# A change to a kernel

A Trainium2 kernel in raw Bass. Each change is traced through the code before it is run; then its result is given, and at the end why.

## The inputs

From the reference program:

~~~python
D_MODEL = 1024
BATCH = 1
SEQ = 2048
DEPTH = 2
N_A_LAYERS = DEPTH // 2
N_B_LAYERS = DEPTH - N_A_LAYERS
ALPHA = (2.0 * DEPTH) ** 0.25
BETA = (8.0 * DEPTH) ** -0.25
LN_EPS = 1e-5
A_HEADS = 4
A_DQK = D_MODEL // 8
A_DV = D_MODEL // 4
A_CHUNK = 64
A_PROJ = 2 * A_HEADS * A_DQK + 2 * A_HEADS * A_DV + 2 * A_HEADS
A_NORM_EPS = 1e-6
B_WINDOWS = (128, 512, 2048)
B_DILATIONS = (1, 4, 16)
B_GROUPS = 3
B_HEADS = 8
B_HEAD_DIM = 64
B_WIDTH = B_HEADS * B_HEAD_DIM
ROPE_THETA = 10000.0
MOE_GROUPS = 4
MOE_EXPERTS_PER_GROUP = 8
MOE_EXPERTS = MOE_GROUPS * MOE_EXPERTS_PER_GROUP
MOE_TOPK = 2
MOE_HIDDEN = D_MODEL // 4
MOE_BLOCK = 128
kernel_name = "yoco_mlstm_dilated_hmoe_deepnorm_adaln"
_drawn_inputs = setup_inputs
def setup_inputs(seed: int = 0) -> dict:
    key = jax.random.key(seed)
    ks = jax.random.split(key, 24)
    f32 = jnp.float32
    d = D_MODEL
    nrm = lambda k, shp: jax.random.normal(k, shp, f32)
    x = nrm(ks[0], (BATCH, SEQ, d))
    c = nrm(ks[1], (BATCH, d))
    offs = jax.random.randint(ks[2], (BATCH, 1), 0, 1024, dtype=jnp.int32)
    positions = (offs + jnp.arange(SEQ, dtype=jnp.int32)[None, :]).astype(jnp.int32)
    ada_w = nrm(ks[3], (DEPTH, d, 6 * d)) * (0.1 * d ** -0.5)
    ada_b = nrm(ks[4], (DEPTH, 6 * d)) * 0.01
    ln_g = 1.0 + 0.02 * nrm(ks[5], (DEPTH, 2, d))
    ln_b = 0.02 * nrm(ks[6], (DEPTH, 2, d))
    a_w_in = nrm(ks[7], (N_A_LAYERS, d, A_PROJ)) * d ** -0.5
    i_bias = 0.1 * nrm(ks[8], (N_A_LAYERS, A_HEADS))
    f_bias = jnp.linspace(3.0, 6.0, A_HEADS, dtype=f32)[None, :] + 0.1 * nrm(ks[9], (N_A_LAYERS, A_HEADS))
    a_b_gate = jnp.concatenate([i_bias, f_bias], axis=-1)
    a_norm_g = 1.0 + 0.02 * nrm(ks[10], (N_A_LAYERS, A_HEADS * A_DV))
    a_w_out = nrm(ks[11], (N_A_LAYERS, A_HEADS * A_DV, d)) * ((A_HEADS * A_DV) ** -0.5 * BETA)
    b_w_kv = nrm(ks[12], (d, 2 * B_GROUPS * B_WIDTH)) * d ** -0.5
    b_w_q = nrm(ks[13], (N_B_LAYERS, d, B_GROUPS * B_WIDTH)) * d ** -0.5
    b_w_o = nrm(ks[14], (N_B_LAYERS, B_WIDTH, d)) * (B_WIDTH ** -0.5 * BETA)
    moe_w_r1 = nrm(ks[15], (DEPTH, d, MOE_GROUPS)) * d ** -0.5
    moe_b_r1 = 0.01 * nrm(ks[16], (DEPTH, MOE_GROUPS))
    moe_w_r2 = nrm(ks[17], (DEPTH, d, MOE_EXPERTS)) * d ** -0.5
    moe_b_r2 = 0.01 * nrm(ks[18], (DEPTH, MOE_EXPERTS))
    moe_w_gate = nrm(ks[19], (DEPTH, MOE_EXPERTS, d, MOE_HIDDEN)) * d ** -0.5
    moe_w_up = nrm(ks[20], (DEPTH, MOE_EXPERTS, d, MOE_HIDDEN)) * d ** -0.5
    moe_w_down = nrm(ks[21], (DEPTH, MOE_EXPERTS, MOE_HIDDEN, d)) * (MOE_HIDDEN ** -0.5 * BETA)
    return {"x": x, "c": c, "positions": positions, "ada_w": ada_w, "ada_b": ada_b,
            "ln_g": ln_g, "ln_b": ln_b, "a_w_in": a_w_in, "a_b_gate": a_b_gate, "a_norm_g": a_norm_g,
            "a_w_out": a_w_out, "b_w_kv": b_w_kv, "b_w_q": b_w_q, "b_w_o": b_w_o,
            "moe_w_r1": moe_w_r1, "moe_b_r1": moe_b_r1, "moe_w_r2": moe_w_r2, "moe_b_r2": moe_b_r2,
            "moe_w_gate": moe_w_gate, "moe_w_up": moe_w_up, "moe_w_down": moe_w_down}
def setup_inputs(seed=0):
    import zlib
    import numpy as np
    out = dict(_drawn_inputs(seed))
    spreads = {}
    factors = {'ada_b': 3.64, 'a_norm_g': 18.5, 'moe_b_r1': 8.0, 'moe_b_r2': 6.613}
    for name, (base, spread) in spreads.items():
        noise = np.random.default_rng([zlib.crc32(name.encode()), seed]).standard_normal(out[name].shape)
        drawn = base * np.exp(spread * noise) if base else spread * noise
        out[name] = __import__('jax').numpy.asarray(drawn.astype(out[name].dtype))
    for name, factor in factors.items():
        out[name] = (out[name] * factor).astype(out[name].dtype)
    return out
~~~

## The kernel

This version passes the check below. Parts that the changes do not touch are left out, as marked.

~~~python
from contextlib import ExitStack
import numpy as np
import concourse.bass as bass
from concourse import mybir
F32 = mybir.dt.float32
F32R = mybir.dt.float32r
I32 = mybir.dt.int32
U32 = mybir.dt.uint32
ALU = mybir.AluOpType
ACT = mybir.ActivationFunctionType
AX_X = mybir.AxisListType.X
ds = bass.ds
P = 128
D = 1024
S = 2048
DEPTH = 2
NT = S // P
KD = D // P
ALPHA = (2.0 * DEPTH) ** 0.25
LN_EPS = 1e-5
AH, DQK, DV = 4, D // 8, D // 4
# ... lines 22 to 26 left out
G, BH, DH = 3, 8, 64
BW = BH * DH
# ... lines 29 to 33 left out
NE = MG * ME
# ... lines 35 to 39 left out
CH = 512
# ... lines 41 to 62 left out
def settle(eng, waited):
    eng.sem_inc(waited, 1)
def wait_from(eng, sem, count):
    if not (isinstance(count, int) and count <= 0):
        eng.wait_ge(sem, count)
# ... lines 68 to 71 left out
    def step(i, parity, whole):
        for stage, lead in stages:
            if whole or 0 <= i + lead < NT:
                stage(i + lead, (parity + lead) % 2)
# ... lines 76 to 83 left out
    def __init__(self, nc, name):
        self.nc, self.name, self.stack, self.sems = nc, name, ExitStack(), []
    def sb(self, name, shape, dtype=F32):
        return self.stack.enter_context(self.nc.sbuf_tensor(f"{self.name}_{name}", shape, dtype))
    def ps(self, name, shape, dtype=F32):
        return self.stack.enter_context(self.nc.psum_tensor(f"{self.name}_{name}", shape, dtype))
    def sem(self, name):
        s = self.stack.enter_context(self.nc.semaphore(f"{self.name}_{name}"))
        self.sems.append(s.num)
        return s
# ... lines 94 to 105 left out
class RopeTables:
    def __init__(self, nc, d, ph):
        HH = DH // 2
# ... lines 109 to 115 left out
    def load(self, sp):
        d = self.d
        sp.dma_start(self.pos[:, :], d["positions"].rearrange("b (c p) -> p (b c)", p=P), allow_slow_non_contiguous=True).then_inc(self.p_in, 16)
        sp.dma_start(self.freq[:, :], d["consts"][:, C_FREQ:C_FREQ + DH // 2]).then_inc(self.p_in, 16)
    def finish(self, sp):
        sp.wait_ge(self.cs_ready, 1)
        sp.dma_start(self.d["cs"], self.cs[:, :, :, :].rearrange("p a c e -> p (a c e)")).then_inc(self.cs_stored, 16)
        sp.wait_ge(self.cs_stored, 16)
    def sines(self, act):
        act.wait_ge(self.r_ready, 1)
        self.nc.scalar.activation(self.cs[:, :, :, :], self.turns[:, :, :, :], ACT.Sin).then_inc(self.cs_ready, 1)
    def angles(self, dve):
# ... lines 128 to 146 left out
        dve.drain()
        lim = 3.1415925
# ... lines 149 to 155 stand in the diff
        cond = ph.sb("cond", [P, KD])
        ones = ph.sb("ones", [P, 1])
        w = ph.sb("w", [P, WB, KD, CH])
        b = ph.sb("b", [1, WB, CH])
        part = ph.sb("part", [P, 2, CH])
        row = ph.sb("row", [1, 2, CH])
        acc = [ph.ps(f"acc{j}", [P, CH]) for j in range(2)]
        c_in, cond_ready, part_ready = ph.sem("c_in"), ph.sem("cond_ready"), ph.sem("part_ready")
        w_in = [ph.sem(f"w_in{j}") for j in range(WB)]
# ... lines 165 to 180 stand in the diff
                    sp.dma_start(w[:, j, :, :], w_dram[:, :, ds(n * CH, CH)]).then_inc(w_in[j], 16)
# ... lines 182 to 193 stand in the diff
                    act.dma_start(d["mod"][0:1, ds(n * CH, CH)], row[:, j % 2, :]).then_inc(stored[j % 2], 16)
                chunks(act, step)
                for j in range(2):
                    act.wait_ge(stored[j], 16 * NCH // 2 + 16)
            @block.tensor
            def _(pe):
                pe.wait_ge(cond_ready, 1)
                def step(n, j):
                    pe.wait_ge(w_in[j], (n - j) * (32 // WB) + 32)
                    pe.wait_ge(row_ready, n + (WB - 1))
# ... lines 204 to 206 left out
                    pe.wait_ge(part_ready, n + 2)
                    nc.tensor.matmul(out, ones[:, :], part[:, j % 2, :], start=False, stop=True).then_inc(acc_ready, 1)
                chunks(pe, step)
            @block.vector
            def _(dve):
                for j in range(2):
# ... lines 213 to 219 stand in the diff
                    for k in range(KP, KD):
                        last, out = k == KD - 1, part[:, j % 2, :]
                        if k == KP:
                            ins = nc.vector.tensor_scalar(out, w[:, j, k, :], cond[:, k:k + 1], None, ALU.mult)
                        else:
                            ins = nc.vector.scalar_tensor_tensor(out, w[:, j, k, :], cond[:, k:k + 1], out, ALU.mult, ALU.add)
                        if last:
                            ins.then_inc(part_ready, 1)
                        else:
                            dve.drain()
                    dve.wait_ge(acc_ready, n + 1)
                    dve.wait_ge(stored[j % 2], 8 * (n - j % 2) + 16)
                    nc.vector.tensor_tensor(row[:, j % 2, :], acc[j % 2][0:1, :], b[:, j, :], ALU.add).then_inc(row_ready, 1)
# ... lines 233 to 235 left out
        eng.dma_start(cols[:, j, :], d["mod"][l, kind * D:(kind + 1) * D].rearrange("(p k) -> p k", k=KD)).then_inc(sem, 16)
class FirstWeights:
    WK, NPF = 2, KD // 2
    def __init__(self, nc):
        self.w = nc.sbuf_tensor("first_w", [P, self.NPF, self.WK, CH], F32).__enter__()
        self.w_in = [nc.semaphore(f"first_w_in{n}").__enter__() for n in range(self.NPF)]
    def load(self, sp, w_dram, col0):
        rows = w_dram.rearrange("(p k) n -> p k n", k=KD)
        for n in range(self.NPF):
            sp.dma_start(self.w[:, n, :, :], rows[:, n * self.WK:(n + 1) * self.WK, col0:col0 + CH]).then_inc(self.w_in[n], 16)
    def wait(self, eng, n, first):
        eng.wait_ge(self.w_in[n % self.NPF], 16 * (first + n // self.NPF + 1))
def project_qk(nc, d, fw):
    NM = S // MACRO
    NGT = 2 * AH
    WC = 2 * QK + NGT
    RING = AH
    with Phase(nc, "pqk") as ph:
        wst = ph.sb("wst", [P, KD, WC - QK])
        ws = ph.sb("ws", [P, 2, KD, WC], F32R)
        bias = ph.sb("bias", [NGT, 1])
        full = ph.sb("full", [P, KD, MACRO])
        hT = ph.sb("hT", [P, 2, 2, KD, MACRO], F32R)
        out = ph.sb("out", [P, 2 * AH, MACRO])
# ... lines 260 to 265 stand in the diff
        WK = 2
        NP = KD // WK
        wk_in = [ph.sem(f"wk_in{g}") for g in range(NP)]
        h_in, hi_ready, lo_ready = ph.sem("h_in"), ph.sem("hi_ready"), ph.sem("lo_ready")
        w_dram = d["a_w_in"][0].rearrange("(p k) n -> p k n", k=KD)
        def macros(eng, step):
# ... lines 272 to 276 left out
        with nc.Block() as block:
            @block.sync
            def _(sp):
                for g, k in enumerate(range(0, KD, WK)):
# ... lines 281 to 286 stand in the diff
                    tok = ds(m * MACRO, MACRO)
                    sp.wait_ge(q_ev, AH * m + AH)
                    settle(sp, waited)
                    sp.dma_start(d["qkT"][0:AH, :, tok].rearrange("h p t -> p h t"), out[:, 0:AH, :]).then_inc(st_q, 16)
                    sp.wait_ge(k_ev, AH * m + AH)
                    settle(sp, waited)
                    sp.dma_start(d["qkT"][AH:2 * AH, :, tok].rearrange("h p t -> p h t"), out[:, AH:2 * AH, :]).then_inc(st_k, 16)
                    sp.wait_ge(g_ev, m + 1)
# ... lines 295 to 300 stand in the diff
            def _(pe):
                def product(out_bank, cols, j, pieces=None):
                    for k in range(KD):
                        if pieces is not None and k % WK == 0:
                            pe.wait_ge(wlo_ready, pieces + k // WK + 1)
# ... lines 306 to 321 left out
            def _(act):
# ... lines 323 to 326 left out
                def load(m):
                    act.dma_start(full[:, :, :], d["hT"][:, :, ds(m * MACRO, MACRO)].rearrange("k p t -> p k t")).then_inc(h_in, 16)
                load(0)
                for g in range(NP):
                    fw.wait(act, g, 4)
                    rows = slice(g * WK, (g + 1) * WK)
                    nc.scalar.activation(ws[:, 0, rows, 0:QK], fw.w[:, g, :, :], ACT.Copy).then_inc(whi_ready, 1)
                rows_hi(0, 0)
                for g in range(NP):
                    act.wait_ge(wk_in[g], 32)
                    rows = slice(g * WK, (g + 1) * WK)
                    nc.scalar.activation(ws[:, 0, rows, QK:WC], wst[:, rows, :], ACT.Copy).then_inc(whi_ready, 1)
                def step(m, j):
                    if not (isinstance(m, int) and m == NM - 1):
                        act.wait_ge(lo_ready, m + 1)
# ... lines 342 to 347 stand in the diff
                            wait_from(act, st_q, 16 * m)
                        nc.scalar.activation(out[:, h, :], mm[h][:, :], ACT.Copy).then_inc(q_ev, 1)
                macros(act, step)
            @block.vector
            def _(dve):
                def weights_lo(cut, before):
                    for g in range(NP):
                        dve.wait_ge(whi_ready, before + g + 1)
                        rows = slice(g * WK, (g + 1) * WK)
                        raw = wst[:, rows, :] if before else fw.w[:, g, :, :]
                        nc.vector.tensor_tensor(ws[:, 1, rows, cut], raw, ws[:, 0, rows, cut], ALU.subtract).then_inc(wlo_ready, 1)
                def rows_lo(m, j):
                    dve.wait_ge(hi_ready, m + 1)
                    nc.vector.tensor_tensor(hT[:, j, 1, :, :], full[:, :, :], hT[:, j, 0, :, :], ALU.subtract).then_inc(lo_ready, 1)
# ... lines 362 to 365 left out
                def step(m, j):
# ... lines 367 to 372 left out
                        nc.vector.tensor_scalar(out[:, AH + h, :], mm[h][:, :], DQK ** -0.5, None, ALU.mult).then_inc(k_ev, 1)
# ... lines 374 to 379 stand in the diff
def gate_rows(nc, d):
    with Phase(nc, "gr") as ph:
# ... lines 382 to 398 left out
        g_in, c_in, out_done = ph.sem("g_in"), ph.sem("c_in"), ph.sem("out_done")
# ... lines 400 to 475 left out
def mlstm(nc, d, mw):
    with Phase(nc, "ml") as ph:
# ... lines 478 to 480 left out
        og = ph.sb("og", [P, 2, D])
# ... lines 482 to 486 left out
        dk = ph.sb("dk", [P, 2, 2, AH])
# ... lines 488 to 494 stand in the diff
        sc = ph.sb("sc", [P, 2, AH, P])
# ... lines 496 to 501 left out
        ht = ph.sb("ht", [P, 2, AH, DV])
# ... lines 503 to 506 left out
        bN = [ph.ps(f"bN{i}", [P, 2, DV]) for i in range(2)]
        bU = [ph.ps(f"bU{i}", [P, 2, DV]) for i in range(2)]
        c_in, k_ready = ph.sem("c_in"), ph.sem("k_ready")
        qk_in = [ph.sem(f"qk_in{j}") for j in range(2)]
        v_in = [ph.sem(f"v_in{j}") for j in range(2)]
        og_in = [ph.sem(f"og_in{j}") for j in range(2)]
# ... lines 513 to 519 stand in the diff
            def _(sp):
                def load_qk(c, j):
                    wait_from(sp, sc_ready, c - 1)
                    settle(sp, waited)
                    tok = ds(c * P, P)
                    sp.dma_start(q[:, j, :, :], d["qkT"][0:AH, :, tok].rearrange("h p t -> p h t")).then_inc(qk_in[j], 16)
                    sp.dma_start(kT[:, j, :, :], d["qkT"][AH:2 * AH, :, tok].rearrange("h p t -> p h t")).then_inc(qk_in[j], 16)
                def load_v(c, j):
                    wait_from(sp, upd_ready, c - 1)
                    settle(sp, waited)
                    sp.dma_start(v[:, j, :, :].rearrange("p h e -> p (h e)"), d["vo"][ds(c * P, P), 0:D]).then_inc(v_in[j], 16)
                def load_og(c, j):
                    wait_from(sp, y_ready, c - 1)
                    settle(sp, waited)
                    sp.dma_start(og[:, j, :], d["vo"][ds(c * P, P), D:2 * D]).then_inc(og_in[j], 16)
                def store(c, j):
                    sp.wait_ge(y_ready, c + 1)
                    settle(sp, waited)
                    sp.dma_start(d["y"][ds(c * P, P), :], y[:, j, :]).then_inc(stored[j], 16)
                sp.dma_start(rowbm[:, :], d["rowbm"]).then_inc(c_in, 16)
                sp.dma_start(colq[:, :, :, :].rearrange("p c q h -> p (c q h)"), d["colq"]).then_inc(c_in, 16)
                sp.dma_start(decay[:, :, :, :].rearrange("p a h c -> p (a h c)"), d["decay"]).then_inc(c_in, 16)
# ... lines 542 to 548 stand in the diff
                skewed(sp, [(load_v, 2), (load_qk, 3), (load_og, 0), (load_later, 0), (store, -2)])
                for j in range(2):
# ... lines 551 to 557 stand in the diff
                    wait_from(pe, iw_ready, c)
                    wait_from(pe, kw_ready, c)
                    pe.wait_ge(qk_in[j], 16 * (c - j) + 32)
                    for h in range(AH):
                        ins = nc.tensor.matmul(bR[:, h, :], sel[:, h, :], rowbm[:, ds(c * P, P)], start=True, stop=True)
# ... lines 563 to 567 left out
                def numerators(c, j):
# ... lines 569 to 572 left out
                    wait_from(pe, ht_ready, c)
# ... lines 574 to 578 left out
                    for h in range(AH):
                        ins = nc.tensor.matmul(bD[:, AH + h:AH + h + 1], kw[:, j, h, :], ones[:, :], start=True, stop=True)
                    ins.then_inc(num_ready, 1)
                    for h in range(AH):
                        ins = nc.tensor.matmul(bU[h // 2][:, h % 2, :], kw[:, j, h, :], v[:, j, h, :], start=True, stop=True)
                    ins.then_inc(upd_ready, 1)
# ... lines 585 to 591 stand in the diff
                    wait_from(act, sc_ready, c)
                    for h in range(AH):
# ... lines 594 to 602 left out
                def root(c, j):
                    act.wait_ge(v_ready, c + 1)
# ... lines 605 to 611 stand in the diff
                skewed(act, [(weights, 1), (own_weights, 1), (divide, 0), (root, -1)])
            @block.vector
            def _(dve):
                nc.vector.memset(C[:, :, :], 0.0)
# ... lines 616 to 622 stand in the diff
                        ins = nc.vector.scalar_tensor_tensor(C[:, h, :], C[:, h, :], dk[:, j, 1, h:h + 1], bU[h // 2][:, h % 2, :], ALU.mult, ALU.add)
                    ins.then_inc(state_ready, 1)
                def columns(c, j):
                    wait_from(dve, state_ready, c - 1)
                    nc.vector.tensor_copy(cq[:, j, :, :], colq[:, ds(c, 1), :, :])
# ... lines 628 to 657 left out
                def normalise(c, j):
# ... lines 659 to 661 left out
                    for h in range(AH):
                        ins = nc.vector.tensor_scalar(ht[:, j, h, :], ht[:, j, h, :], mv[:, j, h, 0:1], std[:, j, 2, h:h + 1], ALU.subtract, ALU.mult)
# ... lines 664 to 680 stand in the diff
        for stage, lead in stages:
            if 0 <= i + lead < NT:
                stage(i + lead, (i + lead) % 2)
class MixerWeights:
    def __init__(self, nc, stack, l):
        self.l, self.K = l, KD if l == 0 else BW // P
        self.w = stack.enter_context(nc.sbuf_tensor(f"mw{l}_w", [P, self.K, D], F32))
# ... lines 688 to 698 stand in the diff
        pool.wait_ge(self.gain_in, 16)
        nc.gpsimd.tensor_scalar(self.gain[:, :], self.gain[:, :], 1.0, None, ALU.add)
        pool.drain()
        for n, (rows, cut) in enumerate(self.pieces):
            pool.wait_ge(self.w_in[n], 16)
            part = self.w[:, rows, cut]
            nc.gpsimd.tensor_tensor(part, part, self.gain[:, cut].rearrange("p (o n) -> p o n", o=1).to_broadcast([P, 2, CH]), ALU.mult).then_inc(self.wg_ready, 1)
def after_mixer(nc, d, l, mw):
    K = KD if l == 0 else BW // P
    W = K * P
    TB = 4
    with Phase(nc, f"am{l}") as ph:
        w, gain, w_in, gain_in, wg_ready, pieces = mw.w, mw.gain, mw.w_in, mw.gain_in, mw.wg_ready, mw.pieces
        ws = ph.sb("ws", [P, 2, K, D], F32R)
        wr = ph.sb("wr", [P, KD, NR])
        br = ph.sb("br", [1, NR])
        ones = ph.sb("ones", [1, P])
# ... lines 716 to 728 left out
        if l:
# ... lines 730 to 734 left out
            og = ph.sb("og", [P, 2, BW])
# ... lines 736 to 738 left out
        acc = [[ph.ps(f"acc{j}{i}", [P, CH]) for i in range(2)] for j in range(2)]
# ... lines 740 to 745 left out
        y_ready, e_in, e_ready, coef_ready, og2_ready, o_used = (ph.sem(s) for s in ("y_ready", "e_in", "e_ready", "coef_ready", "og2_ready", "o_used"))
# ... lines 747 to 752 left out
        with nc.Block() as block:
# ... lines 754 to 838 left out
            def _(act):
# ... lines 840 to 844 left out
                act.dma_start(norm[:, 0, :], d["ln_g"][l, 0:1, :].to_broadcast([P, D])).then_inc(norm_in, 16)
                act.dma_start(norm[:, 1, :], d["ln_b"][l, 0:1, :].to_broadcast([P, D])).then_inc(norm_in, 16)
                def weights_hi(some):
                    for n in some:
                        rows, cut = pieces[n]
# ... lines 850 to 857 stand in the diff
                def branch_weights(c, j):
                    if c % TB == 0:
                        act.wait_ge(e_in, c // TB + 1)
                        part = coef[:, c // TB % 2, :, :, :]
                        nc.scalar.activation(part, part, ACT.Exp).then_inc(e_ready, 1)
                def third_branch(c, j):
                    q, r = c // TB, c % TB
                    act.wait_ge(coef_ready, q + 1)
                    if c >= 2:
                        act.wait_ge(y_ready, c - 1)
                    for h in range(BH):
                        ins = nc.scalar.activation(og2[:, j, h * DH:(h + 1) * DH], o[:, q % 2, r, 2, h * (DH + 2):h * (DH + 2) + DH], ACT.Copy,
                                                   scale=coef[:, q % 2, r, 2, h:h + 1])
# ... lines 871 to 894 left out
            def _(dve):
                v = nc.vector
                v.memset(ones[:, :], 1.0).then_inc(ones_ready, 1)
# ... lines 898 to 900 left out
                def weights_lo(some):
# ... lines 902 to 908 stand in the diff
                def branch_maxima(c, j):
# ... lines 910 to 921 left out
                def branch_coefs(c, j):
# ... lines 923 to 926 left out
                    part = coef[:, q % 2, :, :, :]
# ... lines 928 to 1006 left out
        before = ph.sb("before", [P, P])
        ones = ph.sb("ones", [P, P])
        tokf = ph.sb("tokf", [P, NT])
        rows = ph.sb("rows", [P, P])
# ... lines 1011 to 1045 left out
        rank, total = ph.ps("rank", [P, NT, NE]), ph.ps("total", [P, NT, NE])
# ... lines 1047 to 1068 left out
            def _(act):
                act.wait_ge(e_in, 1)
                nc.scalar.activation(eg[:, :, :], eg[:, :, :], ACT.Exp).then_inc(e_out, 1)
                act.wait_ge(d_in, 1)
                nc.scalar.activation(ex[:, :], dif[:, :], ACT.Exp).then_inc(d_out, 1)
            @block.tensor
            def _(pe):
                pe.wait_ge(both_ready, 1)
                nc.tensor.matmul(rank[:, :, :], before[:, :], both[:, :, :], start=True, stop=True)
                nc.tensor.matmul(total[:, :, :], ones[:, :], both[:, :, :], start=True, stop=True).then_inc(rank_ready, 1)
                for n in range(2 * NT):
                    pe.wait_ge(hot_ready, n + 1)
                    ins = nc.tensor.matmul(slot[:, :, :], ohr[:, n, :], ohb[:, n, :, :], start=(n == 0), stop=(n == 2 * NT - 1))
                ins.then_inc(slot_acc, 1)
# ... lines 1083 to 1181 left out
def experts(nc, d, l):
    JH = HID // P
    with Phase(nc, f"ex{l}") as ph:
# ... lines 1185 to 1193 left out
        WB = 4
# ... lines 1195 to 1204 left out
        acc = [ph.ps(f"acc{i}", [P, CH]) for i in range(2)]
# ... lines 1206 to 1209 left out
        w_in = ph.sem("w_in")
        gu_in = [ph.sem(f"gu_in{j}") for j in range(WB)]
        wd_in, stored = ([ph.sem(f"{n}{j}") for j in range(2)] for n in ("wd_in", "stored"))
        whi_ready, wlo_ready = ph.sem("whi_ready"), ph.sem("wlo_ready")
        x_in = d["pool_dma"](f"ex{l}")
        views = [d[n][l].rearrange("e (p k) n -> e p k n", p=P) for n in ("moe_w_gate", "moe_w_up", "moe_w_down")]
        with nc.Block() as block:
# ... lines 1217 to 1246 left out
                def step(b, j):
                    if not (isinstance(b, int) and b < 2):
                        pool.wait_ge(htp_ready, b - 1)
                    nc.gpsimd.tensor_copy(tokb[:, j:j + 1], tok[:, ds(b, 1)])
                    pool.drain()
                    nc.gpsimd.indirect_dma_start(out=xg[:, j, :], out_offset=None, in_=d["x1"],
                                                 in_offset=bass.IndirectOffsetOnAxis(ap=tokb[:, j:j + 1], axis=0)).then_inc(x_in[j], 16)
# ... lines 1254 to 1334 left out
                def store(b, j):
                    act.wait_ge(y_dve, b + 2)
                    settle(act, waited)
                    act.dma_start(d["ybuf"][ds(b * P, P), :], y[:, j, :]).then_inc(stored[j], 16)
# ... lines 1339 to 1359 left out
            def _(dve):
# ... lines 1361 to 1371 left out
                def output(b, j):
# ... lines 1373 to 1375 left out
                    for half in range(2):
                        cut = slice(half * CH, (half + 1) * CH)
# ... lines 1378 to 1401 left out
                with dve.Fori(0, (NB - 3) // 2) as i:
                    for j in range(2):
                        step(i * 2 + j + 1, (j + 1) % 2, False, False)
                step(NB - 2, 1, False, False)
# ... lines 1406 to 1411 stand in the diff
        self.nc, self.d, CW = nc, d, self.CW
        self.c, self.cond, self.ones = ph.sb("m_c", [P, KD]), ph.sb("m_cond", [P, KD]), ph.sb("m_ones", [P, 1])
        self.w, self.b = ph.sb("m_w", [P, 2, KD, CW]), ph.sb("m_b", [1, 6 * D])
        self.part, self.row = ph.sb("m_part", [P, 2, CW]), ph.sb("m_row", [1, 2, CW])
        self.acc = ph.ps("m_acc", [P, CW])
        self.m_in, self.m_cond_ready, self.part_ready, self.row_ready, self.acc_ready, self.m_waited = (
            ph.sem(s) for s in ("m_in", "m_cond_ready", "m_part_ready", "m_row_ready", "m_acc_ready", "m_waited"))
        self.w_in, self.row_st = ([ph.sem(f"m_{n}{j}") for j in range(2)] for n in ("w_in", "row_st"))
    def sync_start(self, sp):
        sp.dma_start(self.c[:, :], self.d["c"].rearrange("b (p k) -> (b p) k", k=KD)).then_inc(self.m_in, 16)
        sp.dma_start(self.b[:, :], self.d["ada_b"][1:2, :]).then_inc(self.m_in, 16)
    def sync_stages(self, sp):
        CW, w_dram = self.CW, self.d["ada_w"][1].rearrange("(p k) n -> p k n", k=KD)
        def load(c, j):
            wait_from(sp, self.part_ready, c - 1)
            settle(sp, self.m_waited)
            sp.dma_start(self.w[:, j, :, :], w_dram[:, :, ds(c * CW, CW)]).then_inc(self.w_in[j], 16)
        def store(c, j):
            sp.wait_ge(self.row_ready, c + 1)
            settle(sp, self.m_waited)
            sp.dma_start(self.d["mod"][1:2, ds(c * CW, CW)], self.row[:, j, :]).then_inc(self.row_st[j], 16)
        return [(load, 2), (store, -1)]
    def sync_end(self, sp):
        for j in range(2):
            sp.wait_ge(self.row_st[j], 16 * NT // 2)
    def scalar_start(self, act):
        act.wait_ge(self.m_in, 32)
        self.nc.scalar.activation(self.cond[:, :], self.c[:, :], ACT.Silu).then_inc(self.m_cond_ready, 1)
    def tensor_stages(self, pe):
        def total(c, j):
            pe.wait_ge(self.part_ready, c + 1)
            wait_from(pe, self.row_ready, c)
            self.nc.tensor.matmul(self.acc[0:1, :], self.ones[:, :], self.part[:, j, :], start=True, stop=True).then_inc(self.acc_ready, 1)
        return [(total, 0)]
    def vector_start(self, dve):
        self.nc.vector.memset(self.ones[:, :], 1.0)
        dve.drain()
        dve.wait_ge(self.m_cond_ready, 1)
    def vector_stages(self, dve):
# ... lines 1451 to 1460 left out
        def add_bias(c, j):
            dve.wait_ge(self.acc_ready, c + 1)
            wait_from(dve, self.row_st[j], 8 * (c - j))
            v.tensor_tensor(self.row[:, j, :], self.acc[0:1, :], self.b[:, ds(c * self.CW, self.CW)], ALU.add).then_inc(self.row_ready, 1)
        return [(add_bias, -1), (partial, 0)]
class Combine:
    def __init__(self, nc, d, l, ph, lead=0, x2_used=None):
# ... lines 1468 to 1476 left out
        self.cb_in, self.ysum_ready, self.y_used, self.v_ready, self.std_ready, self.x2_ready, self.waited = (
            ph.sem(s) for s in ("cb_in", "ysum_ready", "y_used", "v_ready", "std_ready", "x2_ready", "cb_waited"))
        self.x1_in, self.stored = ([ph.sem(f"{n}{j}") for j in range(2)] for n in ("x1_in", "stored"))
        self.y_in = d["pool_dma"](f"cb{l}")
    def sync_start(self, sp):
        d, l = self.d, self.l
        sp.dma_start(self.dest[:, :, :].rearrange("p c j -> p (c j)"), d["dest"]).then_inc(self.cb_in, 16)
        sp.dma_start(self.norm[:, 0, :], d["ln_g"][l, 1:2, :].to_broadcast([P, D])).then_inc(self.cb_in, 16)
        sp.dma_start(self.norm[:, 1, :], d["ln_b"][l, 1:2, :].to_broadcast([P, D])).then_inc(self.cb_in, 16)
    def sync_stages(self, sp):
        def load(c, j):
            wait_from(sp, self.x2_ready, c - 1)
            settle(sp, self.waited)
            sp.dma_start(self.x1[:, j, :], self.d["x1"][ds(c * P, P), :]).then_inc(self.x1_in[j], 16)
        def store(c, j):
            sp.wait_ge(self.x2_ready, c + 1)
            settle(sp, self.waited)
            sp.dma_start(self.out[ds(c * P, P), :], self.x2[:, j, :]).then_inc(self.stored[j], 16)
        return [(load, self.lead + 2), (store, self.lead - 1)]
    def sync_end(self, sp):
        for j in range(2):
            sp.wait_ge(self.stored[j], 16 * NT // 2)
# ... lines 1499 to 1516 left out
    def vector_start(self, dve):
        dve.wait_ge(self.cb_in, 48)
# ... lines 1519 to 1547 left out
def combine(nc, d, l):
    RB = 4
# ... lines 1550 to 1562 left out
        x1_in, stored = [ph.sem(f"x1_in{j}") for j in range(RB)], [ph.sem(f"stored{j}") for j in range(2)]
# ... lines 1564 to 1568 left out
                def load(c, j):
                    if c >= RB:
                        sp.wait_ge(z_ready, c - RB + 1)
                    sp.dma_start(x1[:, c % RB, :], d["x1"][c * P:(c + 1) * P, :]).then_inc(x1_in[c % RB], 16)
# ... lines 1573 to 1576 left out
                def store(c, j):
                    sp.wait_ge(x2_ready, c + 1)
                    sp.dma_start(d["out"][0][c * P:(c + 1) * P, :], x2[:, j, :]).then_inc(stored[j], 16)
# ... lines 1580 to 1609 left out
                def total(c, j):
                    dve.wait_ge(y_in[c % RB], 32 * (c // RB) + 32)
                    v.tensor_tensor(z[:, j, :], y[:, c % RB, 0, :], y[:, c % RB, 1, :], ALU.add).then_inc(y_used, 1)
                    dve.drain()
                    dve.wait_ge(x1_in[c % RB], 16 * (c // RB) + 16)
                    v.scalar_tensor_tensor(z[:, j, :], x1[:, c % RB, :], ALPHA, z[:, j, :], ALU.mult, ALU.add).then_inc(z_ready, 1)
# ... lines 1616 to 1627 left out
def project(nc, d, which, fw):
    first_layer = which == "vo"
    turned_in = which in ("v", "q")
    fused, roped_out, modulated = which == "k", which in ("k", "q"), which in ("vo", "q")
    HH = DH // 2
    NBK = 2 * AH * DV // CH if first_layer else G
    WC = NBK * CH
    with Phase(nc, f"p{which}") as ph:
        ws = ph.sb("ws", [P, 2, KD, WC], F32R)
        WK = 2
# ... lines 1638 to 1641 left out
        (c_in, cols_ready, whi_ready, wlo_ready, tp_ready, full_ready, hi_ready, lo_ready, mm_ready, ev, roped_ready, rt_ready, rT_ready, csb_ready, waited) = (
            ph.sem(s) for s in ("c_in", "cols_ready", "whi_ready", "wlo_ready", "tp_ready", "full_ready", "hi_ready", "lo_ready", "mm_ready", "ev",
                                "roped_ready", "rt_ready", "rT_ready", "csb_ready", "waited"))
# ... lines 1645 to 1649 left out
        if roped_out:
            cs = ph.sb("cs", [P, 2, NT, HH])
            csb = ph.sb("csb", [P, 2, HH])
            part = ph.sb("part", [P, 4, G, BH, HH])
            roped = ph.sb("roped", [P, G, BH, 2, HH])
            rT = ph.sb("rT", [P, G, 4, P])
            rt = [ph.ps(f"rt{i}", [P, 4, P]) for i in range(G)]
        else:
# ... lines 1658 to 1664 stand in the diff
        w_dram = w_dram if which in ("k", "v") else w_dram[0]
        out_dram = {"vo": "vo", "k": "kT", "v": "v", "q": "qT"}[which]
        full_st, ones_ready = ph.sem("full_st"), ph.sem("ones_ready")
        w_rows = w_dram.rearrange("(p k) n -> p k n", k=KD)
# ... lines 1669 to 1677 left out
        with nc.Block() as block:
            @block.sync
            def _(sp):
# ... lines 1681 to 1689 left out
                def load(c, j):
                    wait_from(sp, (full_ready if modulated else lo_ready) if turned_in else tp_ready, c - 1)
                    settle(sp, waited)
                    if turned_in:
                        sp.dma_start(xT(j), d["x2T"][:, :, ds(c * P, P)].rearrange("k p t -> p k t")).then_inc(x_in[j], 16)
                    else:
                        sp.dma_start(x[:, j, :], x_dram[ds(c * P, P), :]).then_inc(x_in[j], 16)
                def store(c, j):
                    sp.wait_ge(ev, NBK * c + NBK)
                    settle(sp, waited)
                    sp.dma_start(d[out_dram][ds(c * P, P), :], vo[:, j, :, :].rearrange("p g n -> p (g n)")).then_inc(st[j], 16)
# ... lines 1701 to 1900 left out
def attention(nc, d, mw):
    NBLK = S // P
    PER = NBLK // 2
# ... lines 1904 to 1954 left out
        (c_in, s_ready, m_ready, p_ready, t_ready, pT_act, pT_dve, pv_ready, o_ready) = (
            ph.sem(s) for s in ("c_in", "s_ready", "m_ready", "p_ready", "t_ready", "pT_act", "pT_dve", "pv_ready", "o_ready"))
        in_sem, stored = ([ph.sem(f"{n}{j}") for j in range(2)] for n in ("in", "stored"))
# ... lines 1958 to 1971 left out
                def store(hpi):
                    g, hp, par = hpi // HP, hpi % HP, hpi % 2
                    sp.wait_ge(o_ready, PER * (hpi + 1))
                    src = o[:, par, :, :, :].rearrange("p j h e -> p j (h e)")
                    for s_, t_ in zip(split(src, g), by_block(d["o"][g][:, hp * OW:(hp + 1) * OW], g)):
                        sp.dma_start(t_, s_).then_inc(stored[par], 16)
# ... lines 1978 to 1987 left out
            def _(pool):
                mw.fold_gate(nc, pool)
# ... lines 1990 to 2144 left out
~~~

## The check

Each version is built for the chip and then run in the instruction-level simulator with its race detector on. The run must end, and the outputs must be finite and agree with the reference within bounds. A version can fail by a data race, a semaphore race, a deadlock, NaN or inf, wrong values, a read of memory that it has not written, or a refusal by the build. The simulator fills memory that was never written with NaN and refuses most reads of bytes that still belong to an earlier tile. The race detector takes semaphore waits and drains, with what follows from them, as order. Queue order serves between TensorE's matmuls and transposes, except in the row-tile case below; on another engine it does not order a compute instruction's write after an earlier compute instruction's read, whatever the distance. It also counts as data races, when nothing orders them, two engines on one PSUM bank and 32-partition quadrant, reads included; two matmuls from different row tiles of one tiling mode into one bank and quadrant; and two Pool instructions in which different Q7 cores both read or both write the same 16 partitions, the cores being counted from each operand's start partition. A wait on an engine's compute instruction covers its earlier compute instructions. Most reads of SBUF or PSUM bytes last written under another tensor's name are refused, padding included.

## Change 1, to the kernel above

~~~diff
--- before.py
+++ after.py
@@ -149,7 +149,7 @@
         v.tensor_scalar(turns[:, :, :, :], rem[:, :, :, :], lim, -lim, ALU.min, ALU.max)
         dve.drain().then_inc(self.r_ready, 1)
 def modulation(nc, d, fw):
-    NCH = 6 * D // CH
+    NCH = 2 * D // CH
     WB, KP = 4, KD // 2
     with Phase(nc, "mod") as ph:
         c_sb = ph.sb("c", [P, KD])
@@ -165,16 +165,13 @@
         acc_ready, row_ready = ph.sem("acc_ready"), ph.sem("row_ready")
         stored, waited = [ph.sem(f"stored{j}") for j in range(2)], ph.sem("waited")
         w_dram = d["ada_w"][0].rearrange("(p k) n -> p k n", k=KD)
-        tables = RopeTables(nc, d, ph)
         def chunks(eng, step):
-            with eng.Fori(0, NCH // WB) as i:
-                for j in range(WB):
-                    step(i * WB + j, j)
+            for n in range(NCH):
+                step(n, n % WB)
         with nc.Block() as block:
             @block.sync
             def _(sp):
                 sp.dma_start(c_sb[:, :], d["c"].rearrange("b (p k) -> (b p) k", k=KD)).then_inc(c_in, 16)
-                tables.load(sp)
                 sp.sem_inc(row_ready, WB)
                 def step(n, j):
                     sp.wait_ge(row_ready, n + 1)
@@ -182,12 +179,10 @@
                     sp.dma_start(b[:, j, :], d["ada_b"][0:1, ds(n * CH, CH)]).then_inc(w_in[j], 16)
                 chunks(sp, step)
                 fw.load(sp, d["a_w_in"][0], 2 * QK)
-                tables.finish(sp)
             @block.scalar
             def _(act):
                 act.wait_ge(c_in, 16)
                 nc.scalar.activation(cond[:, :], c_sb[:, :], ACT.Silu).then_inc(cond_ready, 1)
-                tables.sines(act)
                 def step(n, j):
                     act.wait_ge(row_ready, n + (WB + 1))
                     settle(act, waited)
@@ -213,7 +208,6 @@
                     dve.sem_inc(stored[j], 16)
                 nc.vector.memset(ones[:, :], 1.0)
                 dve.drain().then_inc(part_ready, 1)
-                tables.angles(dve)
                 dve.wait_ge(cond_ready, 1)
                 def step(n, j):
                     dve.wait_ge(w_in[j], (n - j) * (32 // WB) + 32)
@@ -260,6 +254,7 @@
         gates = ph.sb("gates", [NGT, MACRO])
         mm = [ph.ps(f"mm{i}", [P, MACRO]) for i in range(RING)]
         gt = ph.ps("gt", [P, MACRO])
+        tables = RopeTables(nc, d, ph)
         whi_ready, wlo_ready, mm_ready, q_ev, k_ev, g_ev, g_done = (
             ph.sem(s) for s in ("whi_ready", "wlo_ready", "mm_ready", "q_ev", "k_ev", "g_ev", "g_done"))
         b_in, st_q, st_k, st_g, waited = (ph.sem(s) for s in ("b_in", "st_q", "st_k", "st_g", "waited"))
@@ -281,6 +276,7 @@
                     sp.dma_start(wst[:, k:k + WK, 0:QK], w_dram[:, k:k + WK, QK:2 * QK]).then_inc(wk_in[g], 16)
                     sp.dma_start(wst[:, k:k + WK, QK:WC - QK], w_dram[:, k:k + WK, A_PROJ - NGT:A_PROJ]).then_inc(wk_in[g], 16)
                 sp.dma_start(bias[:, :], d["a_b_gate"][0].rearrange("(h o) -> h o", o=1)).then_inc(b_in, 16)
+                tables.load(sp)
                 sp.wait_ge(wlo_ready, NP)
                 fw.load(sp, d["b_w_kv"], 0)
                 def store(m, j):
@@ -295,6 +291,7 @@
                     settle(sp, waited)
                     sp.dma_start(d["gates"].rearrange("g h t -> (g h) t")[:, tok], gates[:, :]).then_inc(st_g, 16)
                 macros(sp, store)
+                tables.finish(sp)
                 for s in (st_q, st_k, st_g):
                     sp.wait_ge(s, 16 * NM)
             @block.tensor
@@ -342,6 +339,8 @@
                         settle(act, waited)
                         load(m + 1)
                         rows_hi(m + 1, 1 - j)
+                    else:
+                        tables.sines(act)
                     for h in range(AH):
                         act.wait_ge(mm_ready, 2 * AH * m + h + 1)
                         if h == 0:
@@ -374,6 +373,8 @@
                     dve.wait_ge(g_done, m + 1)
                     wait_from(dve, st_g, 16 * m)
                     nc.vector.tensor_scalar(gates[:, :], gt[0:NGT, :], bias[:, 0:1], None, ALU.add).then_inc(g_ev, 1)
+                    if isinstance(m, int) and m == 0:
+                        tables.angles(dve)
                 macros(dve, step)
 QU, QEM, QWS = range(3)
 NQT = 3
@@ -488,7 +489,6 @@
         sel = ph.sb("sel", [AH, AH, P])
         ident = ph.sb("ident", [P, P])
         causal = ph.sb("causal", [P, P])
-        ng = ph.sb("ng", [P, D])
         ones = ph.sb("ones", [P, 1])
         dw = ph.sb("dw", [P, AH, P])
         iwb = ph.sb("iwb", [P, AH, P])
@@ -513,7 +513,7 @@
         stored = [ph.sem(f"stored{j}") for j in range(2)]
         scores_ready, dwin_ready, dw_ready, iw_ready, kw_ready = (ph.sem(x) for x in ("scores_ready", "dwin_ready", "dw_ready", "iw_ready", "kw_ready"))
         sc_ready, num_ready, upd_ready, state_ready = (ph.sem(x) for x in ("sc_ready", "num_ready", "upd_ready", "state_ready"))
-        rden_ready, ht_ready, hn_ready, ng_done, y_ready, waited = (ph.sem(x) for x in ("rden_ready", "ht_ready", "hn_ready", "ng_done", "y_ready", "waited"))
+        rden_ready, ht_ready, hn_ready, y_ready, waited = (ph.sem(x) for x in ("rden_ready", "ht_ready", "hn_ready", "y_ready", "waited"))
         cq_ready, v_ready, std_ready = ph.sem("cq_ready"), ph.sem("v_ready"), ph.sem("std_ready")
         with nc.Block() as block:
             @block.sync
@@ -542,7 +542,6 @@
                 sp.dma_start(sel[:, :, :], d["consts"][0:AH, C_SEL:C_SEL + AH * P].rearrange("k (h p) -> k h p", h=AH)).then_inc(c_in, 16)
                 sp.dma_start(ident[:, :], d["consts"][:, C_ID:C_ID + P]).then_inc(c_in, 16)
                 sp.dma_start(causal[:, :], d["consts"][:, C_CAUSAL:C_CAUSAL + P]).then_inc(c_in, 16)
-                sp.dma_start(ng[:, :], d["a_norm_g"][0:1, :].to_broadcast([P, D])).then_inc(c_in, 16)
                 def load_later(c, j):
                     if isinstance(c, int) and c == 0:
                         mw.load(sp, d)
@@ -551,7 +550,7 @@
                     sp.wait_ge(stored[j], 16 * NT // 2)
             @block.tensor
             def _(pe):
-                pe.wait_ge(c_in, 16 * 7)
+                pe.wait_ge(c_in, 16 * 6)
                 pe.wait_ge(k_ready, 1)
                 def scores(c, j):
                     wait_from(pe, sc_ready, c)
@@ -585,7 +584,7 @@
                 skewed(pe, [(scores, 1), (numerators, 0)])
             @block.scalar
             def _(act):
-                act.wait_ge(c_in, 16 * 7)
+                act.wait_ge(c_in, 16 * 6)
                 def weights(c, j):
                     act.wait_ge(cq_ready, c + 1)
                     act.wait_ge(scores_ready, c + 1)
@@ -605,7 +604,7 @@
                     nc.scalar.activation(std[:, j, 1, :], std[:, j, 0, :], ACT.Sqrt).then_inc(std_ready, 1)
                 def divide(c, j):
                     act.wait_ge(rden_ready, c + 1)
-                    wait_from(act, ng_done, c - 1)
+                    wait_from(act, y_ready, c - 1)
                     for h in range(AH):
                         ins = nc.scalar.activation(ht[:, j, h, :], bN[h // 2][:, h % 2, :], ACT.Copy, scale=rden[:, j, h:h + 1])
                     ins.then_inc(ht_ready, 1)
@@ -616,7 +615,7 @@
                 nc.vector.memset(n[:, :], 0.0)
                 nc.vector.memset(ones[:, :], 1.0)
                 dve.drain().then_inc(k_ready, 1)
-                dve.wait_ge(c_in, 16 * 7)
+                dve.wait_ge(c_in, 16 * 6)
                 def state(c, j):
                     dve.wait_ge(upd_ready, c + 1)
                     for h in range(AH):
@@ -664,17 +663,10 @@
                     ins.then_inc(hn_ready, 1)
                 def gate(c, j):
                     dve.wait_ge(og_in[j], 8 * (c - j) + 16)
-                    dve.wait_ge(ng_done, c + 1)
-                    nc.vector.tensor_tensor(y[:, j, :], y[:, j, :], og[:, j, :], ALU.mult).then_inc(y_ready, 1)
+                    wait_from(dve, stored[j], 8 * (c - j))
+                    dve.wait_ge(hn_ready, c + 1)
+                    nc.vector.tensor_tensor(y[:, j, :], ht[:, j, :, :].rearrange("p h e -> p (h e)"), og[:, j, :], ALU.mult).then_inc(y_ready, 1)
                 skewed(dve, [(statistics, -1), (own_logs, 1), (gate, -2), (weigh, 1), (denominators, 0), (state, 0), (columns, 2), (normalise, -1)])
-            @block.gpsimd
-            def _(pool):
-                pool.wait_ge(c_in, 16 * 7)
-                def norm_gain(c, j):
-                    pool.wait_ge(hn_ready, c + 1)
-                    wait_from(pool, stored[j], 8 * (c - j))
-                    nc.gpsimd.tensor_tensor(y[:, j, :], ht[:, j, :, :].rearrange("p h e -> p (h e)"), ng[:, :], ALU.mult).then_inc(ng_done, 1)
-                skewed(pool, [(norm_gain, -1)])
 def straight(eng, stages):
     most, least = max(lead for _, lead in stages), min(lead for _, lead in stages)
     for i in range(-most, NT - least):
@@ -688,11 +680,16 @@
         self.gain = stack.enter_context(nc.sbuf_tensor(f"mw{l}_gain", [P, D], F32))
         self.pieces = [(slice(k, k + 2), slice(half * CH, (half + 1) * CH)) for half in range(2) for k in range(0, self.K, 2)]
         self.w_in = [stack.enter_context(nc.semaphore(f"mw{l}_w_in{n}")) for n in range(len(self.pieces))]
+        if l == 0:
+            self.ng = stack.enter_context(nc.sbuf_tensor("mw0_ng", [P, self.K], F32))
+            self.ng_in = stack.enter_context(nc.semaphore("mw0_ng_in"))
         self.gain_in = stack.enter_context(nc.semaphore(f"mw{l}_gain_in"))
         self.wg_ready = stack.enter_context(nc.semaphore(f"mw{l}_wg_ready"))
     def load(self, sp, d):
         w_dram = (d["a_w_out"] if self.l == 0 else d["b_w_o"])[0].rearrange("(p k) n -> p k n", k=self.K)
         sp.dma_start(self.gain[:, :], d["mod"][self.l:self.l + 1, 2 * D:3 * D].to_broadcast([P, D])).then_inc(self.gain_in, 16)
+        if self.l == 0:
+            sp.dma_start(self.ng[:, :], d["a_norm_g"][0].rearrange("(p k) -> p k", k=self.K)).then_inc(self.ng_in, 16)
         for n, (rows, cut) in enumerate(self.pieces):
             sp.dma_start(self.w[:, rows, cut], w_dram[:, rows, cut]).then_inc(self.w_in[n], 16)
     def fold_gate(self, nc, pool):
@@ -850,8 +847,11 @@
                         if l:
                             act.wait_ge(wg_ready, n + 1)
                         else:
+                            act.wait_ge(mw.ng_in, 16)
                             act.wait_ge(w_in[n], 16)
-                        nc.scalar.activation(ws[:, 0, rows, cut], w[:, rows, cut], ACT.Copy).then_inc(whi_ready, 1)
+                            nc.scalar.activation(ws[:, 0, rows.start, cut], w[:, rows.start, cut], ACT.Copy, scale=mw.ng[:, rows.start:rows.start + 1])
+                            rows = slice(rows.start + 1, rows.stop)
+                        nc.scalar.activation(ws[:, 0, rows, cut], w[:, rows, cut], ACT.Copy, scale=1.0 if l else mw.ng[:, rows]).then_inc(whi_ready, 1)
                 def rest_of_weights(c, j):
                     if c == 0 and l == 0:
                         weights_hi(range(HALF, 2 * HALF))
@@ -902,7 +902,12 @@
                     for n in some:
                         rows, cut = pieces[n]
                         dve.wait_ge(whi_ready, n + 1)
-                        v.tensor_tensor(ws[:, 1, rows, cut], w[:, rows, cut], ws[:, 0, rows, cut], ALU.subtract).then_inc(wlo_ready, 1)
+                        if l:
+                            v.tensor_tensor(ws[:, 1, rows, cut], w[:, rows, cut], ws[:, 0, rows, cut], ALU.subtract).then_inc(wlo_ready, 1)
+                        else:
+                            for k in range(rows.start, rows.stop):
+                                ins = v.scalar_tensor_tensor(ws[:, 1, k, cut], w[:, k, cut], mw.ng[:, k:k + 1], ws[:, 0, k, cut], ALU.mult, ALU.subtract)
+                            ins.then_inc(wlo_ready, 1)
                 def rest_of_weights(c, j):
                     if c == 0 and l == 0:
                         weights_lo(range(HALF, 2 * HALF))
@@ -1406,6 +1411,79 @@
                 step(NB - 1, 0, False, True)
                 turned(NB - 1)
                 output(NB - 1, 0)
+class RestOfModulation:
+    CW, PER = 128, 2
+    def __init__(self, nc, d, ph):
+        self.nc, self.d, CW = nc, d, self.CW
+        assert NT * self.PER * CW == 4 * D
+        self.c, self.cond, self.ones = ph.sb("r_c", [P, KD]), ph.sb("r_cond", [P, KD]), ph.sb("r_ones", [P, 1])
+        self.w, self.b = ph.sb("r_w", [P, 2, KD, CW]), ph.sb("r_b", [1, 2, 2, CW])
+        self.part, self.row = ph.sb("r_part", [P, 2, CW]), ph.sb("r_row", [1, 2, CW])
+        self.acc = ph.ps("r_acc", [P, CW])
+        self.r_in, self.r_cond_ready, self.ones_ready, self.part_ready, self.row_ready, self.acc_ready, self.r_waited = (
+            ph.sem(s) for s in ("r_in", "r_cond_ready", "r_ones_ready", "r_part_ready", "r_row_ready", "r_acc_ready", "r_waited"))
+        self.w_in, self.row_st = ([ph.sem(f"r_{n}{s}") for s in range(2)] for n in ("w_in", "row_st"))
+    def cut(self, n):
+        return ds(n * self.CW + 2 * D, self.CW)
+    def sync_start(self, sp):
+        sp.dma_start(self.c[:, :], self.d["c"].rearrange("b (p k) -> (b p) k", k=KD)).then_inc(self.r_in, 16)
+    def sync_stages(self, sp):
+        w_dram = self.d["ada_w"][0].rearrange("(p k) n -> p k n", k=KD)
+        def load(c, j):
+            for s in range(2):
+                n = c * 2 + s
+                wait_from(sp, self.part_ready, n - 1)
+                if s == 0:
+                    wait_from(sp, self.row_ready, n - 2)
+                settle(sp, self.r_waited)
+                sp.dma_start(self.w[:, s, :, :], w_dram[:, :, self.cut(n)]).then_inc(self.w_in[s], 16)
+                sp.dma_start(self.b[:, j, s, :], self.d["ada_b"][0:1, self.cut(n)]).then_inc(self.w_in[s], 16)
+        def store(c, j):
+            for s in range(2):
+                n = c * 2 + s
+                sp.wait_ge(self.row_ready, n + 1)
+                settle(sp, self.r_waited)
+                sp.dma_start(self.d["mod"][0:1, self.cut(n)], self.row[:, s, :]).then_inc(self.row_st[s], 16)
+        return [(load, 0), (store, -1)]
+    def sync_end(self, sp):
+        for s in range(2):
+            sp.wait_ge(self.row_st[s], 16 * NT)
+    def scalar_start(self, act):
+        act.wait_ge(self.r_in, 16)
+        self.nc.scalar.activation(self.cond[:, :], self.c[:, :], ACT.Silu).then_inc(self.r_cond_ready, 1)
+    def tensor_stages(self, pe):
+        def total(c, j):
+            if isinstance(c, int) and c == 0:
+                pe.wait_ge(self.ones_ready, 1)
+            for s in range(2):
+                n = c * 2 + s
+                pe.wait_ge(self.part_ready, n + 1)
+                wait_from(pe, self.row_ready, n)
+                self.nc.tensor.matmul(self.acc[0:1, :], self.ones[:, :], self.part[:, s, :], start=True, stop=True).then_inc(self.acc_ready, 1)
+        return [(total, -1)]
+    def vector_start(self, dve):
+        self.nc.vector.memset(self.ones[:, :], 1.0).then_inc(self.ones_ready, 1)
+        dve.wait_ge(self.r_cond_ready, 1)
+    def vector_stages(self, dve):
+        v = self.nc.vector
+        def partial(c, j):
+            for s in range(2):
+                n = c * 2 + s
+                dve.wait_ge(self.w_in[s], 32 * c + 32)
+                wait_from(dve, self.acc_ready, n - 1)
+                out = self.part[:, s, :]
+                v.tensor_scalar(out, self.w[:, s, 0, :], self.cond[:, 0:1], None, ALU.mult)
+                for k in range(1, KD):
+                    dve.drain()
+                    ins = v.scalar_tensor_tensor(out, self.w[:, s, k, :], self.cond[:, k:k + 1], out, ALU.mult, ALU.add)
+                ins.then_inc(self.part_ready, 1)
+        def add_bias(c, j):
+            for s in range(2):
+                n = c * 2 + s
+                dve.wait_ge(self.acc_ready, n + 1)
+                wait_from(dve, self.row_st[s], 16 * c)
+                v.tensor_tensor(self.row[:, s, :], self.acc[0:1, :], self.b[:, j, s, :], ALU.add).then_inc(self.row_ready, 1)
+        return [(partial, 0), (add_bias, -1)]
 class LaterModulation:
     CW = 6 * D // NT
     def __init__(self, nc, d, ph):
@@ -1658,7 +1736,7 @@
             VC = CH if first_layer else BH * VW
             vo = ph.sb("vo", [P, 2, NBK, VC])
         cb = Combine(nc, d, 0, ph, lead=3, x2_used=tp_ready) if fused else None
-        lm = LaterModulation(nc, d, ph) if which == "v" else None
+        lm = LaterModulation(nc, d, ph) if which == "v" else RestOfModulation(nc, d, ph) if first_layer else None
         x = cb.x2 if fused else ph.sb("x", [P, 2, D])
         x_dram = d["x"][0] if first_layer else d.get("x2")
         w_dram, col0 = {"vo": (d.get("a_w_in"), 2 * QK), "k": (d.get("b_w_kv"), 0), "v": (d.get("b_w_kv"), QW), "q": (d.get("b_w_q"), 0)}[which]
~~~

### Trace

**Step 1. The hunks in order.**
- `modulation`: `NCH` goes from 12 to 4. `chunks` becomes a Python loop. `RopeTables` and its four calls leave.
- `project_qk`: `tables` is built there. It is loaded after `bias`, its angles come at DVE `m == 0`, its sines in the ACT `else` branch of the last macro, and `finish` after the stores.
- `mlstm`: `ng`, `ng_done` and the Pool block go. `c_in` drops from 7 to 6 DMAs. `divide` waits on `y_ready`, and `gate` reads `ht`.
- `MixerWeights`: `ng` [P, 8] and `ng_in` are added for l = 0.
- `after_mixer`: `weights_hi` and `weights_lo` scale by `ng`.
- `RestOfModulation` is new, with one bank `acc`, `w`, `b`, `part` and `row`. `project` builds it for "vo".

**Step 2. Modulation.** 2·1024/512 gives NCH = 4, so n = 0..3 and j = n. The `w_in[j]` wait is (n−j)·8+32 = 32, which is two DMAs. `stored[j]` starts at 16 and takes two stores (n = j and j+2), making 48. The final wait is 16·4//2+16 = 48. `row_ready` starts at 4 and act waits for n+5, the row of chunk n. The counts agree, and row 0 of `mod` is filled for columns 0..2047.

**Step 3. Rope tables in `project_qk`.** Does `tables.sines` ever get its `r_ready`? It is raised by `angles`, traced only for an integer m equal to 0. The body of `macros` is left out, so whether the first trip is peeled cannot be read. The use of `wait_from` and of the first-macro `pieces` suggests peeling, but does not prove it. If it is peeled, DVE runs `angles` after gates 0, needing only `p_in`, whose DMAs precede the stores on SP. ACT then waits in its last macro and PE's earlier macros are unaffected. `finish` comes after the stores, which need ACT evacuations issued after `sines`. No cycle forms in that case. The space total needs `MACRO`, which is left out.

**Step 4. `mlstm` counts.** The remaining `c_in` DMAs are `rowbm`, `colq`, `decay`, `sel`, `ident` and `causal`: six, matching 16·6.

`divide(c)` overwrites `ht[:, j]`, last read by `gate(c-2)`, whose completion makes `y_ready` c−1. The new wait asks exactly that. At DVE iteration i the order is gate(i−2), then denominators(i), which feeds divide(i). So the wait is met before it is needed. For c = 2, gate(0) sits in iteration 2, ahead of denominators(2), and its `hn_ready` 1 came from normalise(0) in iteration 1.

`gate` waits `hn_ready` c+1 before reading `ht`. It waits `stored[j]` 8(c−j) before writing `y`: for c = 3, j = 1 that is 16, one store. The last store total of 128 agrees with 16·NT//2. That hunk orders its accesses.

**Step 5. Gain folded into the weights.** Is the row order right? `w_dram` is "(p k) n" and `ng` is "(p k)", with K = 8 in both, so row p·8+k meets gain p·8+k. The `gate` product is elementwise, so a channel gain moves into the matching weight row.

ACT waits `ng_in` and `w_in[n]`. It writes row k without an increment and row k+1 with `whi_ready`. DVE's wait on the second covers the first and, through ACT, the `ng` load. For rows (0,2) the second call has shapes [P,1,512] and scale [P,1]. The operands are SBUF and the per-partition scalars are fp32, which the Trainium skill's "ScalarE: Activation LUTs" and "VectorE: DVE Perf Modes" allow. `ws` low is w·ng − hi, the same split as before.

**Step 6. RestOfModulation, loads and slots.** The assertion is 16·2·128 = 4096. Columns run from 2048 to 6143.

`load(c)` waits `part_ready` n−1, so partial n−2, the former user of `w[:, s]`, is finished. It also waits `row_ready` 2c−2, so add_bias(c−2) has finished with `b[:, j]`. `w_in[s]` gains 32 per c, and partial waits 32c+32. The next pair of DMAs is issued only after that partial, so the increments do not mix. `row_st[s]` at 16c covers the store of c−1, and the end value 256 is reached at c = 15. `ones_ready` orders the memset before the first matmul.

**Step 7. Is the single bank `acc` compatible with the stage order?** The lines are:
- DVE partial: `wait_from(dve, self.acc_ready, n - 1)`
- PE total: `pe.wait_ge(self.part_ready, n + 1)`, `wait_from(pe, self.row_ready, n)`
- DVE add_bias: `dve.wait_ge(self.acc_ready, n + 1)`, then it increments `row_ready`
- order: `return [(partial, 0), (add_bias, -1)]`

`skewed` runs each step's stages in list order. The first trips by hand:
- DVE iteration 0 runs partial(0): n = 0 waits −1 and n = 1 waits 0, so both are skipped. `part_ready` = 2. add_bias(−1) does not exist.
- PE total(0): n = 0 needs part 1 and row 0, so it runs and `acc_ready` = 1. n = 1 needs part 2, present, and `row_ready` ≥ 1. That comes only from add_bias(0), s = 0.
- DVE iteration 1 runs partial(1) first. n = 2 waits `acc_ready` ≥ 1, present, giving `part_ready` = 3. n = 3 waits `acc_ready` ≥ 2, the matmul of n = 1.
- That matmul waits for add_bias(0), s = 0, which stands behind partial(1) on the DVE queue.

Nothing on the printed lines pre-increments `row_ready` or `acc_ready`. DVE sits at `acc_ready` = 1 wanting 2, and PE at `row_ready` = 0 wanting 1. The loop closes.

**Step 8. Could the splice change this?** `LaterModulation` returns `[(add_bias, -1), (partial, 0)]`, the opposite order, and has one matmul per trip. Here there are two per trip over one bank, so the second total needs the first row's evacuation before the next trip's second partial. The lines of `project` that merge the stages are left out and unchanged. Appending the list, or placing its first item ahead of its second, keeps partial(1) before add_bias(0). Only a reordering splice would avoid the cycle. In a middle trip, c = 7, partial s = 1 waits acc ≥ 14, matmul 13 waits row ≥ 13, and that is add_bias(6), s = 0, again behind. The last trip has the same form, though it is never reached.

**Step 9. Weighing.** Modulation, `mlstm` and the gain fold close on their counts. The `macros` peel and two space totals stay unseen. The cycle in "vo" holds on any schedule, since every edge is a semaphore wait or in-order issue, and `project` for "vo" comes before `project_qk`, which reads the `hT` and the later `mod` columns. The forecast is that the run stops there with DVE and PE waiting on each other.

Verdict before the run: it deadlocks (chance of passing: 7 in 100).

### Result

The version deadlocked.

~~~text
DeadlockException: Deadlock detected!
simulate(): machine quiescent with 11 timeline(s) still parked — deadlock:
  Core 0: DVE waits for PE, PE waits for DVE.
  The program has branches, so an instruction said to be still to come may never run.
  Core 0: DVE is stuck at I-1903 (TensorScalarPtr, kernel.py:1475): pvo_r_acc_ready (Sem150) is 1 and must be >= 2. PE I-848 (Matmult, kernel.py:1462) would add 1, but PE is stuck at it; 14 more instructions would add to it.
  Core 0: PE is stuck at I-848 (Matmult, kernel.py:1462): pvo_r_row_ready (Sem149) is 0 and must be >= 1. DVE I-1919 (TensorTensor, kernel.py:1485) would add 1, but comes 15 instructions after I-1903, where DVE is stuck; 15 more instructions would add to it.
  Core 0: PL is stuck at I-2254 (TensorTensor, kernel.py:1965): pvo_hi_ready (Sem132) is 3 and must be >= 4. DVE I-1924 (TensorCopy, kernel.py:1937) would add 1, but comes 18 instructions after I-1903, where DVE is stuck; 4 more instructions would add to it.
  Core 0: ACT is stuck at I-1705 (RegisterAlu, just before kernel.py:1869): pvo_tp_ready (Sem130) is 3 and must be >= 4. PE I-885 (Matmult, kernel.py:1828) would add 1, but comes 34 instructions after I-848, where PE is stuck; 4 more instructions would add to it.
  Core 0: SP is stuck at I-274 (EventSemaphore, just before 
~~~

## Trying a fix

Step 7 found this cycle. `pvo_r_acc_ready` is 1 with DVE wanting 2 in `partial` for n = 3, and `pvo_r_row_ready` is 0 with PE wanting 1 in `total` for n = 1. The awaited `add_bias` comes 15 instructions behind DVE's stop. The stages must swap.

~~~diff
--- before.py
+++ after.py
@@ -1484,5 +1484,5 @@
                 wait_from(dve, self.row_st[s], 16 * c)
                 v.tensor_tensor(self.row[:, s, :], self.acc[0:1, :], self.b[:, j, s, :], ALU.add).then_inc(self.row_ready, 1)
-        return [(partial, 0), (add_bias, -1)]
+        return [(add_bias, -1), (partial, 0)]
 class LaterModulation:
     CW = 6 * D // NT
~~~

With `add_bias(c - 1)` first, row 2c-1 frees `acc` for matmul 2c-1, and `partial(c)` then finds `acc_ready` at 2c. Loads, stores and buffer waits keep their counts; `row_st` asks only for stores from an earlier SP trip. The order matches `LaterModulation`. The left-out splice in `project` and the first and last trips of `macros` remain risks, since the deadlock hid every later phase. A pass is the likelier end. Chance of passing: 77 in 100.

The patched version passed the check.

The run confirms that the swapped stage list ends the deadlock and that the phases it hid pass as well; a chip was not tried. The patch cures the fault, adds no wait and keeps the change whole. In the forecast, "row 2c-1 frees `acc` for matmul 2c-1" holds as a count: `row_ready` 2c-1 is raised by the row of n = 2c-2.

## Why change 1 failed

Each engine meets its own waits in program order, by the code; the Trainium skill's "PSUM — Partial Sum Buffer" calls VectorE's queue strict FIFO. Before the change, `modulation` ended each chunk's `step` with that chunk's own row, so no row stood behind a later chunk's partial; it also had two `acc` banks and started `row_ready` at `WB`. A chip would hang too (not run).

The trace in hindsight. The forecast was right, and step 7 decided it. Step 8's middle trip recounts: n = 15 waits for `acc_ready` 14, and matmul 13 waits for `row_ready` 13, which comes from n = 12.

Step 9's claim that `project_qk` "reads the `hT` and the later `mod` columns" is unsupported in its second half: no printed line of `project_qk` reads `mod`.

Step 8 rested on the left-out splice in `project`; the reported distance of 15 instructions settles it. Step 3 rested on the left-out `macros`, and left the space total open. The patched version keeps those lines and passed, so both doubts are settled for the check.

To carry over. When a pipelined stage handles more pieces per trip than it has accumulator slots, run its first trips by hand, in its stage order, until a slot is reused across a trip. A consumer of the slot that stands behind a producer of the next trip can close a cycle between the engines.
